# A change to a kernel

A Trainium2 kernel in raw Bass. Each change is traced through the code before it is run; then its result is given, and at the end why.

## The inputs

From the reference program:

~~~python
D_MODEL = 1024
BATCH = 1
SEQ = 512
DEPTH = 2
DA_HEADS = 4
DA_QK = 64
DA_V = 2 * DA_QK
DA_WIDTH = DA_HEADS * DA_V
ROPE_DIM = DA_QK // 4
ROPE_THETA = 500000.0
Q_BLOCK = 128
SC_WIDTH = 256
SC_CONV = 3
S5_WIDTH = 256
S5_GROUP = 16
S5_GROUPS = S5_WIDTH // S5_GROUP
S5_STATE = 64
M2_HEADS = 4
M2_HEAD_DIM = 64
M2_WIDTH = M2_HEADS * M2_HEAD_DIM
M2_GROUPS = 2
M2_STATE = 128
M2_CONV = 4
M2_CHUNK = 128
M2_XBC = M2_WIDTH + 2 * M2_GROUPS * M2_STATE
D_MIX = DA_WIDTH + SC_WIDTH + S5_WIDTH + M2_WIDTH
OFF_Q = 0
OFF_K = OFF_Q + DA_WIDTH
OFF_V = OFF_K + DA_WIDTH
OFF_SC = OFF_V + DA_WIDTH
OFF_S5 = OFF_SC + 3 * SC_WIDTH
OFF_M2Z = OFF_S5 + S5_WIDTH
OFF_M2XBC = OFF_M2Z + M2_WIDTH
OFF_M2DT = OFF_M2XBC + M2_XBC
D_PROJ = OFF_M2DT + M2_HEADS
D_FF = 2816
FFN_CONV = 3
EPS = 1e-6
kernel_name = "hybrid_parallel_heads_diffattn_shortconv_s5_ssd"
~~~

The reference program's inputs, by name, type and shape:

~~~text
x: float32 [1, 512, 1024]
ln1_g: float32 [2, 1024]
w_in: float32 [2, 1024, 3588]
qk_norm_g: float32 [2, 2, 64]
da_lambda: float32 [2, 4, 64]
subln_g: float32 [2, 128]
sc_conv_w: float32 [2, 3, 256]
s5_lam_re: float32 [2, 16, 64]
s5_lam_im: float32 [2, 16, 64]
s5_log_dt: float32 [2, 16]
s5_b_re: float32 [2, 16, 64, 16]
s5_b_im: float32 [2, 16, 64, 16]
s5_c_re: float32 [2, 16, 16, 64]
s5_c_im: float32 [2, 16, 16, 64]
s5_d: float32 [2, 256]
s5_w_glu: float32 [2, 256, 256]
s5_b_glu: float32 [2, 256]
m2_conv_w: float32 [2, 4, 768]
m2_conv_b: float32 [2, 768]
m2_dt_bias: float32 [2, 4]
m2_a_log: float32 [2, 4]
m2_d: float32 [2, 4]
m2_norm_g: float32 [2, 256]
w_out: float32 [2, 1280, 1024]
ln2_g: float32 [2, 1024]
ffn_w_gate: float32 [2, 1024, 2816]
ffn_w_up: float32 [2, 1024, 2816]
ffn_conv_w: float32 [2, 3, 2816]
ffn_w_down: float32 [2, 2816, 1024]
~~~

## The kernel

This version passes the check below. Parts that the changes do not touch are left out, as marked.

~~~python
from contextlib import ExitStack
import numpy as np
import concourse.bass as bass
from concourse import mybir
F32 = mybir.dt.float32
F32R = mybir.dt.float32r
BF16 = mybir.dt.bfloat16
ALU = mybir.AluOpType
ACT = mybir.ActivationFunctionType
AX = mybir.AxisListType.X
L = 2
D, T, P = 1024, 512, 128
KD = D // P
NQ = T // P
HEADS, QK = 4, 64
# ... lines 16 to 18 left out
SJ, SH = 8, 32
M2H, M2P = 4, 64
FF, FHALF = 22, 11
MIXA, MIXB, MIXC, MIXD = 0, 4, 6, 8
# ... lines 23 to 29 stand in the diff
NIN = 28
FINE, COARSE = 32, 16
NT = FINE + COARSE
# ... lines 33 to 57 left out
def build(nc, A):
    with ExitStack() as ctx:
        arena_end = [0]
        def sb(name, shape, dt=F32, at=None):
            size = int(np.prod(shape[1:])) * (2 if dt == BF16 else 4)
            size = -(-size // 32) * 32
            off = arena_end[0] if at is None else at
            if at is None:
                arena_end[0] += size
            offsets[name] = off
            return nc.alloc_sbuf_tensor_at(name, list(shape), dt, offset=base + off)
        def sem(name):
            return ctx.enter_context(nc.semaphore(name))
        offsets = {}
# ... lines 72 to 76 left out
        mh = sb("mh", [P, FHALF, T], F32R)
        ml = sb("ml", [P, FHALF, T], F32R)
        raw = sb("raw", [P, 2, FHALF * P])
        wh = sb("wh", [P, 2, FHALF * P], F32R)
        wl = sb("wl", [P, 2, FHALF * P], F32R)
        qk = sb("qk", [P, 8, T])
# ... lines 83 to 87 left out
        pad = sb("pad", [P, 2, 4 + T])
        G = sb("G", [P, 6, T])
# ... lines 90 to 99 stand in the diff
        def early(name, shape, dt=F32):
            t = sb(name, shape, dt, at=pre_end[0])
# ... lines 102 to 106 left out
        assert pre_end[0] <= offsets["ml"] + MIXC * T * 4
        pre_end[0] = offsets["ml"] + MIXD * T * 4
# ... lines 109 to 130 stand in the diff
        rho_all = sb("rho_all", [P, L, SJ])
        partner1 = sb("partner", [P, T], at=offsets["hst"])
# ... lines 133 to 141 left out
        bank = [ctx.enter_context(nc.psum_tensor(f"bank{b}", [P, T], F32)) for b in range(8)]
        ident, ones, tri, block1, cap = [
# ... lines 144 to 148 left out
        dve_bank = [sem(f"dve_bank{b}") for b in range(8)]
        act_bank = [sem(f"act_bank{b}") for b in range(8)]
        dve_free = [sem(f"dve_free{b}") for b in range(8)]
        act_free = [sem(f"act_free{b}") for b in range(8)]
        unit_done, unit_out, resid = sem("unit_done"), sem("unit_out"), sem("resid")
# ... lines 154 to 160 left out
        mats_full, out_done = sem("mats_full"), sem("out_done")
        dve_own, pool_own = sem("dve_own"), sem("pool_own")
        par_ready, setup_exp, setup_exp_done, phase_ready, phase_sin = [
            sem(n) for n in ("par_ready", "setup_exp", "setup_exp_done", "phase_ready", "phase_sin")]
        xh_full, sq_full, sq_free, xk_ready, rms_ready = [
            sem(n) for n in ("xh_full", "sq_full", "sq_free", "xk_ready", "rms_ready")]
        wdt_ready, dt_ready, dt_abs, dt_exp, adt_ready = [
            sem(n) for n in ("wdt_ready", "dt_ready", "dt_abs", "dt_exp", "adt_ready")]
        conv_out, xbc_silu, decay_go, decay_exp, z_silu = [
            sem(n) for n in ("conv_out", "xbc_silu", "decay_go", "decay_exp", "z_silu")]
# ... lines 171 to 178 stand in the diff
        em_full, em_high, mixed_ready = sem("em_full"), sem("em_high"), sem("mixed_ready")
        partner_in = [sem(f"partner_in{p}") for p in range(2)]
        sqk_ready, qk_rms, qk_done, v_ready = [sem(n) for n in ("sqk_ready", "qk_rms", "qk_done", "v_ready")]
        exp_go, exp_done, probs_ready, probs_turned = [
            sem(n) for n in ("exp_go", "exp_done", "probs_ready", "probs_turned")]
        head_copied, osq_ready, head_ln, onorm_done = [
            sem(n) for n in ("head_copied", "osq_ready", "head_ln", "onorm_done")]
        g_ready, g_silu, h_ready, h_high, hid_ready = [
            sem(n) for n in ("g_ready", "g_silu", "h_ready", "h_high", "hid_ready")]
        def counter():
            at = {}
            def nth(s, k=1):
                at[s.num] = at.get(s.num, 0) + k
                return at[s.num]
            return nth
        def chain(own):
            at = [0]
# ... lines 196 to 201 left out
        def unit_out_of(l, s):
            return l * (NIN + 4 * FHALF) + s + 1
        def par_of(l, name, i=0, n=1):
            return par_all[:, l, PARAMS[name][0] + i:PARAMS[name][0] + i + n]
# ... lines 206 to 215 left out
        COLS = [group[1] for group, _, _ in UNITS]
# ... lines 217 to 220 left out
        def _(sp):
# ... lines 222 to 233 left out
            sp.dma_start(par_all[:, :, :], A["par"]).then_inc(par_loaded, 16)
            for i in range(KD):
                sp.dma_start(x[:, i, :], A["x"][:, i, :]).then_inc(x_loaded[i], 16)
# ... lines 237 to 239 left out
            sp.dma_start(cst[:, :], A["cst"]).then_inc(cst_loaded, 16)
            sp.dma_start(pre[:, :, :], A["pre"]).then_inc(pre_loaded, 16)
# ... lines 242 to 260 stand in the diff
            sp.wait_ge(out_done, 16 * KD)
        @blk.gpsimd
        def _(pool):
            nth = counter()
            own, owned = chain(pool_own)
            tt = nc.gpsimd.tensor_tensor
            unit = iter(range(len(UNITS)))
            temp_free = []
            def low():
                g = next(unit)
                p, cols = g % 2, COLS[g]
                pool.wait_ge(wh_full, g + 1)
                if g >= 2:
# ... lines 274 to 313 stand in the diff
                f_re, f_im = [factors[:, i, l].unsqueeze(2).broadcast_to(cs) for i in range(2)]
                t = [G[:, 2 + i // 2, (i % 2) * SJ * SH:(i % 2 + 1) * SJ * SH].rearrange("p (a b) -> p a b", a=SJ)
# ... lines 316 to 318 left out
                tt(t[2], c_re, f_im, ALU.mult)
                own(tt(t[3], c_im, f_re, ALU.mult))
# ... lines 321 to 340 stand in the diff
        def _(pe):
            mm = nc.tensor.matmul
# ... lines 343 to 346 left out
            def claim(b, freed, k=1):
                if b in free_at:
                    pe.wait_ge(*free_at[b])
                if freed is xbc_silu:
                    raised(unit_out)
                free_at[b] = (freed, raised(freed, k))
# ... lines 353 to 395 left out
            def dt_rows():
# ... lines 397 to 401 left out
                w.then_inc(dve_bank[5], 1)
            def dt_turn():
                pe.wait_ge(dve_free[5], raised(dve_free[5], 0))
                claim(5, dve_free[5])
# ... lines 406 to 439 stand in the diff
                    claim(i, glu_full)
                    for k in range(2):
                        w = mm(bank[i][:, :], wglu[:, k, i * P:(i + 1) * P], u[:, k, :], start=(k == 0), stop=(k == 1))
                    w.then_inc(act_bank[i], 1)
# ... lines 444 to 508 left out
            def scores(n):
                h, q = n // NQ, n % NQ
                banks = (2, 3, 6, 7)[2 * (n % 2):2 * (n % 2) + 2]
                rows = [slice(QK * c, QK * c + QK) for c in range(2)]
# ... lines 513 to 546 left out
            for l in range(L):
# ... lines 548 to 556 left out
                def beside(s):
                    if s == 6:
# ... lines 559 to 569 stand in the diff
                        m2_turn(1)
# ... lines 571 to 573 left out
                    if s == 9:
                        m2_decays(0)
                        pe.wait_ge(xbc_silu, 6 * l + 6)
# ... lines 577 to 592 stand in the diff
                        s5_in(l, 0)
                    if s == 14:
                        s5_in(l, 1)
                    if 17 <= s <= 24:
# ... lines 597 to 614 stand in the diff
                        scores(n + 2)
# ... lines 616 to 643 left out
        def _(act):
            fn = nc.scalar.activation
# ... lines 646 to 648 left out
            def flat(ap):
                return ap.rearrange("p a b -> p (a b)")
            def prep(n=1):
                for _ in range(n):
                    g = next(unit)
                    p, cols = g % 2, COLS[g]
# ... lines 655 to 698 left out
            for l in range(L):
# ... lines 700 to 706 left out
                def m2_head(h):
                    act.wait_ge(logs_ready, nth(logs_ready))
                    fn(m2buf[h % 2][0], m2buf[h % 2][0], ACT.Exp)
                    fn(m2buf[h % 2][1], bank[4][:, :], ACT.Exp).then_inc(m2_exp, 1)
                def m2_square(i):
                    act.wait_ge(yz_ready, nth(yz_ready))
                    fn(xbc[:, 2 + i, :], xbc[:, i, :], ACT.Square).then_inc(m2sq_ready, 1)
# ... lines 714 to 725 stand in the diff
                    ln_exp_tables()
                def v_copy(h):
                    act.wait_ge(act_bank[4], nth(act_bank[4]))
                    fn(v[:, :, h * P:(h + 1) * P], bank[4][:, :].rearrange("p (t c) -> p t c", t=NQ),
# ... lines 730 to 735 stand in the diff
                    if s == 2:
                        act.wait_ge(dt_abs, nth(dt_abs))
                        fn(s16[:, 1, :], s16[:, 1, :], ACT.Exp, scale=-1.0).then_inc(dt_exp, 1)
                    if 3 <= s <= 8:
                        act.wait_ge(conv_out, nth(conv_out))
                        fn(xbc[:, s - 3, :], bank[unit_bank(s - 1)][:, :], ACT.Silu).then_inc(xbc_silu, 1)
# ... lines 742 to 757 left out
                    if s == 15:
                        emit(MIXB + 1, G[:, 5, :])
                        m2_square(1)
# ... lines 761 to 767 stand in the diff
                        act.wait_ge(act_bank[4], nth(act_bank[4]))
# ... lines 769 to 780 stand in the diff
                        act.wait_ge(exp_go, nth(exp_go))
                        fn(G[:, 2 * s + c, 0:w], bank[(2, 3, 6, 7)[2 * s + c]][:, 0:w], ACT.Exp,
                           bias=soft[:, s, c:c + 1], accum_out=soft[:, s, 2 + c:3 + c]).then_inc(exp_done, 1)
                def head_square():
                    act.wait_ge(head_copied, nth(head_copied))
                    fn(pad[:, 0, 4:4 + T], ssum[:, :], ACT.Square).then_inc(osq_ready, 1)
                def head_log(b):
                    act.wait_ge(act_bank[b], nth(act_bank[b]))
                    fn(rbc[:, :], bank[b][:, :], ACT.Ln, scale=1.0 / P, bias=eps).then_inc(head_ln, 1)
                def head_rms(h):
                    act.wait_ge(head_ln, l * HEADS + h + 1)
# ... lines 792 to 798 stand in the diff
                    if n > NQ and n % NQ == 3:
                        head_rms(n // NQ - 1)
                    act.wait_ge(act_bank[4], nth(act_bank[4]))
                    w = (n % NQ + 1) * P
                    fn(G[:, 4 + n % 2, 0:w], bank[4][:, 0:w], ACT.Copy).then_inc(probs_turned, 1)
                    if n == 0:
                        for i, gate in enumerate((sA, sB)):
                            act.wait_ge(act_bank[i], nth(act_bank[i]))
# ... lines 807 to 855 left out
        def _(dve):
            nth = counter()
            own, owned = chain(dve_own)
            tt, ts, stt = nc.vector.tensor_tensor, nc.vector.tensor_scalar, nc.vector.scalar_tensor_tensor
            copy = nc.vector.tensor_copy
            MUL, ADD, SUB = ALU.mult, ALU.add, ALU.subtract
            outs, sums = counter(), counter()
            freed = counter()
            def flat(ap):
                return ap.rearrange("p a b -> p (a b)")
            def after(i):
                own(i)
                dve.wait_ge(dve_own, owned())
            def low_tile(l, k, gain):
                dve.wait_ge(xh_full, nth(xh_full))
                stt(xl[:, k, :], x[:, k, :], par_of(l, gain, k), xh[:, k, :].bitcast(F32), MUL, SUB).then_inc(xk_ready, 1)
                nth(sq_full)
            def norm_tile(l, k, gain, summed):
                low_tile(l, k, gain)
                dve.wait_ge(sq_full, nth(sq_full, 0))
# ... lines 876 to 884 stand in the diff
                if bias is None:
# ... lines 886 to 977 left out
            def s5_phases(l, part):
                ph, kk, lo = [flat(t[:]) for t in phases[l]]
                shape, js = [P, SJ, NT], slice(l * SJ, (l + 1) * SJ)
# ... lines 981 to 1007 left out
            def s5_values(l):
# ... lines 1009 to 1021 left out
                tt(A_, A_, B_, ADD)
# ... lines 1023 to 1028 stand in the diff
                for l in range(L):
                    dal = pre[:, l, PRE["dal"]].rearrange("p (a b c) -> p a b c", a=2, b=2)
# ... lines 1031 to 1033 left out
            def lambda_factors():
                dve.wait_ge(late_loaded, 32)
                dve.wait_ge(lam_exp, 1)
                after(tt(mlam_all[:, :], lam2[:, :, 1], lam2[:, :, 0], SUB))
# ... lines 1038 to 1049 stand in the diff
                dve.wait_ge(dve_own, owned() - 1)
                own(tt(re, re, sn, MUL))
                dve.wait_ge(dve_own, owned() - 1)
                own(tt(im, im, sn, MUL))
                dve.wait_ge(dve_own, owned() - 1)
# ... lines 1055 to 1082 stand in the diff
                dve.wait_ge(dve_free[7], freed(dve_free[7]))
                tt(s16[:, 6, :], s16[:, 5, :], s16[:, 4, :], SUB).then_inc(decay_go, 1)
# ... lines 1085 to 1144 left out
            def sc_conv(l, i):
                dve.wait_ge(dve_own, owned())
                own(taps(G[:, 4 + i, :], i, [par_of(l, "scw", 3 * i + k) for k in range(3)]))
            def sc_gate(i):
                n = scaled(G[:, 0, :], i)
                dve.wait_ge(unit_out, n)
                tt(G[:, 4 + i, :], G[:, 0, :], G[:, 4 + i, :], MUL).then_inc(em_full, 1)
            def qk_finish(l, t):
                p, q = t % 2, qk[:, t, :]
                own(stt(q, G[:, p, :], par_of(l, "qkg", p), cosT, MUL, MUL))
                dve.wait_ge(partner_in[p], 32 * (4 * l + t // 2 + 1))
                dve.wait_ge(act_free[4], nth(act_free[4]))
                after(stt(bank[4][:, :], partner[p], par_of(l, "partg", p), bank[5][:, :], MUL, MUL))
                after(tt(bank[4][:, :], q, bank[4][:, :], ADD))
# ... lines 1159 to 1206 left out
            s5_values(0)
# ... lines 1208 to 1214 stand in the diff
                        n = scaled(pad[:, s % 2, 4:4 + T], unit_bank(s))
# ... lines 1216 to 1280 left out
                    if s == 16:
                        dve.wait_ge(m2_rms, nth(m2_rms))
# ... lines 1283 to 1289 stand in the diff
                        qk_finish(l, s - 17)
                    if s >= 24:
# ... lines 1292 to 1303 stand in the diff
                for n in range(STEPS):
# ... lines 1305 to 1309 left out
                        maxima(n + 2)
# ... lines 1311 to 1317 stand in the diff
                    if n >= NQ and n % NQ == 0:
# ... lines 1319 to 1349 left out
QK_ROWS = [(0, d) for d in PLAIN + PAIRS] + [(1, d) for d in PAIRS + PLAIN]
def constants():
# ... lines 1352 to 1356 left out
    cos, sin = np.ones((P, T)), np.zeros((P, T))
# ... lines 1358 to 1367 left out
    return c, np.stack([cos, sin], axis=1).astype(np.float32)
def layout(inp):
# ... lines 1370 to 1375 left out
    sc, s5, z, xbc, dt = 1536, 2304, 2560, 2816, 3584
    order = [w[:, :, s5:z], w[:, :, xbc:dt], w[:, :, z:xbc], w[:, :, sc + 256:sc + 512], w[:, :, sc + 512:s5],
             w[:, :, sc:sc + 256]]
    for h in range(HEADS):
        rows = np.array([h * P + c * QK + d for c, d in QK_ROWS])
# ... lines 1381 to 1403 left out
    put("s5d", tiled(inp["s5_d"]))
# ... lines 1405 to 1418 left out
    rates[:, 3 * RATES:] = np.concatenate([np.arange(FINE), FINE * np.arange(COARSE)])
    pre[:, :, PRE["dal"]] = inp["da_lambda"].reshape(1, L, 4 * QK)
# ... lines 1421 to 1439 stand in the diff
        "w_oe": units(inp["w_out"], HEADS, KEARLY), "w_ol": units(inp["w_out"], 0, HEADS),
        "w_gu": gu, "w_dn": dn, "bmat": bmat, "cmat": cmat, "wglu": wglu,
    }
def kernel(**inputs):
# ... lines 1444 to 1448 left out
    A = {k[3:]: nc.dram_tensor(k, a.shape, mybir.dt.from_np(a.dtype), kind="ExternalInput").ap()
         for k, a in arrays.items()}
    A["out"] = nc.dram_tensor("out_x", (P, KD, T), F32, kind="ExternalOutput").ap()
# ... lines 1452 to 1454 left out
~~~

## The check

Each version is built for the chip and then run in the instruction-level simulator with its race detector on. The run must end, and the outputs must be finite and agree with the reference within bounds. A version can fail by a data race, a semaphore race, a deadlock, NaN or inf, wrong values, a read of memory that it has not written, or a refusal by the build. The simulator fills memory that was never written with NaN and refuses most reads of bytes that still belong to an earlier tile. The race detector takes semaphore waits and drains, with what follows from them, as order. Queue order serves between TensorE's matmuls and transposes, except in the row-tile case below; on another engine it does not order a compute instruction's write after an earlier compute instruction's read, whatever the distance. It also counts as data races, when nothing orders them, two engines on one PSUM bank and 32-partition quadrant, reads included; two matmuls from different row tiles of one tiling mode into one bank and quadrant; and two Pool instructions in which different Q7 cores both read or both write the same 16 partitions, the cores being counted from each operand's start partition. A wait on an engine's compute instruction covers its earlier compute instructions. Most reads of SBUF or PSUM bytes last written under another tensor's name are refused, padding included.

## Change 1, to the kernel above

~~~diff
--- before.py
+++ after.py
@@ -23,7 +23,9 @@
 MIXED = 10
 KEARLY = MIXED - HEADS
 STEPS = HEADS * NQ
-TABLE_AT = [2, 5, 14, 16, 18, 20, 22, 24]
+CH, NC = 4, T // 4
+BLOCKS = 3
+GROUPS = -(-2 * SJ // BLOCKS)
 BESIDE = [3, 5, 7, 9, 11, STEPS - 1]
 HEAD_BANK = [1, 1, 0, 6]
 EPS = 1e-6
@@ -90,10 +92,17 @@
         rbc = sb("rbc", [P, T])
         ssum = sb("ssum", [P, T])
         sA, sB, sC, sD = [sb(f"s5{n}", [P, T], at=offsets["mh"] + i * T * 4) for i, n in enumerate("abcd")]
-        uswap = sb("uswap", [P, 2, T], at=offsets["mh"] + MIXC * T * 4)
-        s5im2 = sb("s5i", [P, T], at=offsets["ml"] + MIXC * T * 4)
+        powered = sb("s5_powered", [P, 2, SJ, CH, SH], at=offsets["mh"] + MIXB * T * 4)
+        y_turned = sb("s5_y", [P, 2, T], at=offsets["mh"] + MIXC * T * 4)
+        u_chunks = sb("s5_chunks", [P, SJ, NC], at=offsets["ml"] + MIXC * T * 4)
+        c_state = [sb(f"s5_states{i}", [P, SJ, CH, SH], at=offsets[n] + MIXD * T * 4) for i, n in enumerate(("ml", "mh"))]
+        kernels = sb("s5_kernels", [P, 2, 2 * CH - 1, SH], at=offsets["mh"])
+        product = sb("s5_product", [P, SJ, CH, SH], at=offsets["mh"] + 2 * T * 4)
+        b_chunk = [sb(f"s5_inputs{n}", [P, BLOCKS, P], at=offsets[t] + (p * FHALF * P + KD * P) * 4)
+                   for n, (t, p) in enumerate((t, p) for t in ("raw", "wh", "wl") for p in range(2))]
         sE, rotc, rots, s5t = [sb(f"s5{n}", [P, T], at=offsets["ml"] + i * T * 4) for i, n in enumerate("efgh")]
         ex = [sb(f"ex{i}", [P, T], at=offsets[n] + (FHALF - 1) * T * 4) for i, n in enumerate(("mh", "ml"))]
+        y_chunk = (rotc, rots)
         tab = [(rotc, rots), (ssum, ex[1])]
         m2buf = [(G[:, 1], G[:, 2]), (G[:, 3], ex[0][:, :])]
         pre_end = [offsets["ml"] + MIXB * T * 4]
@@ -109,22 +118,24 @@
         ones0 = early("ones_first", [P, P])
         phases = []
         for l in range(L):
-            pre_end[0] = (offsets["mh"] + MIXB * T * 4, offsets["qk"])[l]
+            pre_end[0] = offsets["qk"]
             phases.append([early(f"{n}{l}", [P, SJ, NT]) for n in ("phase", "turns")])
-            pre_end[0] = (offsets["mh"] + MIXD * T * 4, offsets["qk"] + 2 * T * 4)[l]
+            pre_end[0] = offsets["qk"] + 2 * T * 4
             phases[l].append(early(f"phase_low{l}", [P, SJ, NT]))
         s8 = sb("s8", [P, 16, L, SJ])
         thh = sb("thh", [P, L * SJ], F32R)
         rates = sb("rates", [P, 3 * RATES + NT])
         eps_all = sb("eps", [P, 1])
-        bmat = sb("bmat", [P, 2, 2, P])
+        bmat = sb("bmat", [P, 2, SJ, SH])
         cmat = sb("cmat", [P, L, 2, SJ * SH])
         factors = sb("factors", [P, 2, L, SJ])
         cf = sb("cf", [P, 2, SJ, SH])
+        local = [sb(f"s5_local{i}", [P, 4, P], at=offsets[n]) for i, n in enumerate(("bmat", "cf"))]
+        rho_powers = sb("rho_powers", [P, SJ, CH + 1])
+        powers = sb("powers", [P, 2, SJ, CH + 1])
         wglu = sb("wglu", [P, 2, 256])
         xds = sb("xds", [P, NQ - 1, M2H, M2P])
         s5im = sb("s5im", [P, T], at=offsets["xds"])
-        imag = (s5im, s5im2)
         hst = sb("hst", [P, NQ - 1, M2H, M2P])
         wdt = sb("wdt", [P, KD, SH], at=offsets["hst"])
         rot = sb("rot", [P, L, 2, SJ, NT])
@@ -171,8 +182,11 @@
         xbt_ready, logs_ready, m2_exp, mix_ready, mix_read = [
             sem(n) for n in ("xbt_ready", "logs_ready", "m2_exp", "mix_ready", "mix_read")]
         yz_ready, m2sq_ready, m2_rms = sem("yz_ready"), sem("m2sq_ready"), sem("m2_rms")
-        tab_full, tab_free, cf_ready, s5_scanned = sem("tab_full"), sem("tab_free"), sem("cf_ready"), sem("s5_scanned")
-        u_swapped = sem("u_swapped")
+        tab_full, cf_ready, s5_scanned = sem("tab_full"), sem("cf_ready"), sem("s5_scanned")
+        powered_ready, states_ready, b_copied, kernels_copied, local_copied, y_copied = [
+            sem(n) for n in ("powered_ready", "states_ready", "b_copied", "kernels_copied", "local_copied", "y_copied")]
+        chunked = [sem(f"u_chunked{i}") for i in range(2)]
+        y_back = [sem(f"y_back{i}") for i in range(2)]
         s5w_ready, s5w_read, s5im_ready, s5x_ready, s5x_read, s5_summed, y_ready, gelu_done, glu_full = [
             sem(n) for n in ("s5w_ready", "s5w_read", "s5im_ready", "s5x_ready", "s5x_read", "s5_summed",
                              "y_ready", "gelu_done", "glu_full")]
@@ -242,19 +256,30 @@
             for g in range(2, len(UNITS)):
                 weights(g)
                 l, s = divmod(g, len(UNITS) // L)
+                if s == 2:
+                    if l:
+                        sp.wait_ge(glu_full, 2 * l)
+                    sp.dma_start(bmat[:, :, :, :], A["bmat"][l]).then_inc(mats_full, 16)
+                    sp.dma_start(wglu[:, :, :], A["wglu"][l]).then_inc(mats_full, 16)
                 if g == 2:
                     sp.dma_start(rotary[:, :, :], A["rotary"]).then_inc(late_loaded, 16)
                     sp.dma_start(cmat[:, :, :, :], A["cmat"]).then_inc(late_loaded, 16)
-                if s == 3:
-                    if l:
-                        sp.wait_ge(glu_full, 2 * l)
-                    for dst, name in ((bmat, "bmat"), (wglu, "wglu")):
-                        flat = "p a b c -> p (a b c)" if name != "wglu" else "p a b -> p (a b)"
-                        sp.dma_start(dst[:].rearrange(flat), A[name][l]).then_inc(mats_full, 16)
                 if s == 5:
                     sp.wait_ge(unit_out, unit_out_of(l, 1))
-                    for to, of in ((0, P // 2), (P // 2, 0)):
-                        sp.dma_start(uswap[to:to + P // 2, :, :], u[of:of + P // 2, :, :]).then_inc(u_swapped, 16)
+                if 5 <= s <= 8:
+                    i = (s - 5) // 2
+                    for r in range(2 * (s - 5) % 4, 2 * (s - 5) % 4 + 2):
+                        for j in range(4):
+                            sp.dma_start(u_chunks[SH * r:SH * r + SH, 4 * i + j, :],
+                                         u[SH * j:SH * j + SH, i, (CH - 1 - r) * NC:(CH - r) * NC]).then_inc(chunked[i], 16)
+                if s in (17, 18, 21, 22):
+                    i = (s - 17) // 4
+                    if s % 4 == 1:
+                        sp.wait_ge(y_copied, 2 * l + i + 1)
+                    for t in range(2 * (s % 4 - 1), 2 * (s % 4)):
+                        for j in range(4):
+                            sp.dma_start(y_turned[SH * j:SH * j + SH, i, t * NC:(t + 1) * NC],
+                                         y_chunk[i][SH * t:SH * t + SH, j * NC:(j + 1) * NC]).then_inc(y_back[i], 16)
             for i in range(KD):
                 sp.wait_ge(resid, L * 4 * KD - KD + i + 1)
                 sp.dma_start(A["out"][:, i, :], x[:, i, :]).then_inc(out_done, 16)
@@ -274,40 +299,56 @@
                     pool.wait_ge(unit_done, g - 1)
                 tt(wl[:, p, 0:cols], raw[:, p, 0:cols], wh[:, p, 0:cols].bitcast(F32),
                    ALU.subtract).then_inc(wl_full, 1)
-            def table(l, j):
-                if j < 2:
+            def after(i):
+                own(i)
+                pool.wait_ge(pool_own, owned())
+            def table(l, i, c):
+                if i == c == 0:
                     pool.wait_ge(unit_out, unit_out_of(l, 0))
+                shape, js = [P, 4, COARSE, FINE // CH], slice(4 * i, 4 * i + 4)
+                coarse = [rot[:, l, k, js, FINE:NT].unsqueeze(3).broadcast_to(shape) for k in range(2)]
+                fine = [rot[:, l, k, js, 0:FINE:CH].unsqueeze(2).broadcast_to(shape) for k in range(2)]
+                out, t = [k[:, :].rearrange("p (j a b) -> p j a b", j=4, a=COARSE) for k in (tab[i][c], s5t)]
+                own(tt(out, coarse[c], fine[0], ALU.mult))
+                after(tt(t, coarse[1 - c], fine[1], ALU.mult))
+                w = tt(tab[i][c][:, :], tab[i][c][:, :], s5t[:, :], ALU.add if c else ALU.subtract)
+                if c:
+                    w.then_inc(tab_full, 1)
+                    pool.wait_ge(tab_full, 2 * l + i + 1)
                 else:
-                    pool.wait_ge(tab_free, l * (SJ - 2) + j - 1)
-                shape = [P, COARSE, FINE]
-                cc, sc = [rot[:, l, i, j, FINE:NT].unsqueeze(2).broadcast_to(shape) for i in range(2)]
-                cfn, sfn = [rot[:, l, i, j, 0:FINE].unsqueeze(1).broadcast_to(shape) for i in range(2)]
-                cos, sin = [t[:, :] for t in tab[j % 2]]
-                cos3, sin3, t3 = [t.rearrange("p (a b) -> p a b", a=COARSE) for t in (cos, sin, s5t[:, :])]
-                tt(cos3, cc, cfn, ALU.mult)
-                if temp_free:
-                    pool.wait_ge(*temp_free.pop())
-                own(tt(t3, sc, sfn, ALU.mult))
-                pool.wait_ge(pool_own, owned())
-                own(tt(cos, cos, s5t[:, :], ALU.subtract))
-                tt(sin3, sc, cfn, ALU.mult)
-                pool.wait_ge(pool_own, owned())
-                own(tt(t3, cc, sfn, ALU.mult))
-                pool.wait_ge(pool_own, owned())
-                tt(sin, sin, s5t[:, :], ALU.add).then_inc(tab_full, 1)
-                temp_free.append((tab_full, l * SJ + j + 1))
-            def s5_imaginary(l, j):
-                cs, sn = [t[:, :] for t in tab[j % 2]]
+                    after(w)
+            def power_terms(l, n):
+                shape, c = [P, SJ, CH, SH], n // 3
+                if n == 0:
+                    pool.wait_ge(unit_out, unit_out_of(l, 0))
+                    pool.wait_ge(mats_full, 32 * (l + 1))
+                if n % 3 == 2:
+                    tt(powered[:, c], powered[:, c], product[:], ALU.add if c else ALU.subtract).then_inc(powered_ready, 1)
+                    pool.wait_ge(powered_ready, 2 * l + c + 1)
+                    return
+                b = bmat[:, n % 3].unsqueeze(2).broadcast_to(shape)
+                a = powers[:, (c, 1 - c)[n % 3], :, 0:CH].unsqueeze(3).broadcast_to(shape)
+                after(tt((powered[:, c], product[:])[n % 3], b, a, ALU.mult))
+            def state_terms(l, n):
+                shape, c = [P, SJ, CH, SH], n // 3
+                if n % 3 == 2:
+                    tt(c_state[c][:], c_state[c][:], product[:], ALU.subtract if c else ALU.add).then_inc(states_ready, 1)
+                    pool.wait_ge(states_ready, 2 * l + c + 1)
+                    return
+                k = (c, 1 - c)[n % 3]
+                a = powers[:, n % 3, :, 1:CH + 1].unsqueeze(3).broadcast_to(shape)
+                after(tt((c_state[c][:], product[:])[n % 3], cf[:, k].unsqueeze(2).broadcast_to(shape), a, ALU.mult))
+            def s5_imaginary(l, i):
+                cs, sn = [t[:, :] for t in tab[i]]
                 pool.wait_ge(s5w_ready, nth(s5w_ready, 2))
-                if j > 1:
-                    pool.wait_ge(s5_summed, l * SJ + j - 1)
-                im = imag[j % 2][:, :]
+                if i:
+                    pool.wait_ge(s5_summed, 2 * l + i)
+                im = s5im[:, :]
                 tt(im, sB[:, :], sn, ALU.mult)
-                pool.wait_ge(*temp_free.pop())
                 tt(s5t[:, :], sD[:, :], cs, ALU.mult).then_inc(s5w_read, 1)
-                pool.wait_ge(s5w_read, l * SJ + j + 1)
+                pool.wait_ge(s5w_read, 2 * l + i + 1)
                 tt(im, im, s5t[:, :], ALU.add).then_inc(s5im_ready, 1)
-                temp_free.append((s5im_ready, l * SJ + j + 1))
+                pool.wait_ge(s5im_ready, 2 * l + i + 1)
             def output_matrix(l):
                 cs = [P, SJ, SH]
                 c_re, c_im = [cmat[:, l, i].rearrange("p (b c) -> p b c", b=SJ) for i in range(2)]
@@ -321,20 +362,33 @@
                 pool.wait_ge(pool_own, owned())
                 tt(cf[:, 0], t[0], t[1], ALU.add)
                 tt(cf[:, 1], t[2], t[3], ALU.subtract).then_inc(cf_ready, 1)
+                pool.wait_ge(cf_ready, l + 1)
             nc.gpsimd.memset(ones0[:, :], 1.0)
             nc.gpsimd.memset(eps_all[:, :], EPS).then_inc(ones_ready, 1)
             for l in range(L):
                 low()
                 for s in range(NIN - 1):
                     low()
-                    if s == 3:
+                    if s == 1:
+                        power_terms(l, 0)
+                        nc.gpsimd.memset(kernels[:, :, :, :], 0.0)
+                    if 2 <= s <= 4:
+                        for n in ((1, 2), (3,), (4, 5))[s - 2]:
+                            power_terms(l, n)
+                    if s == 5:
                         pool.wait_ge(late_loaded, 32)
                         output_matrix(l)
-                    if s in TABLE_AT:
-                        table(l, TABLE_AT.index(s))
-                    if s == 11 or s == 15 or s >= 17 and s % 2:
-                        s5_imaginary(l, 0 if s == 11 else (s - 13) // 2)
-                s5_imaginary(l, SJ - 1)
+                    if 6 <= s <= 7:
+                        table(l, 0, s - 6)
+                    if 8 <= s <= 11:
+                        for n in ((0,), (1, 2), (3,), (4, 5))[s - 8]:
+                            state_terms(l, n)
+                    if s == 11:
+                        s5_imaginary(l, 0)
+                    if 12 <= s <= 13:
+                        table(l, 1, s - 12)
+                    if s == 15:
+                        s5_imaginary(l, 1)
                 for _ in range(16 + 2 * (2 * FHALF + 8)):
                     low()
         @blk.tensor
@@ -406,34 +460,56 @@
                 for t in range(NQ):
                     w = mm(bank[5][:, t * M2H:(t + 1) * M2H], G[:, 5, t * P:(t + 1) * P], pick, start=True, stop=True)
                 w.then_inc(dve_bank[5], 1)
-            def s5_in(l, j):
-                if j == 0:
-                    pe.wait_ge(unit_out, unit_out_of(l, 1))
-                    pe.wait_ge(mats_full, 32 * (l + 1))
-                    pe.wait_ge(cf_ready, nth(cf_ready))
-                    pe.wait_ge(u_swapped, 32 * (l + 1))
-                r = SH * (j % 4)
+            def s5_inputs(l, n):
+                pe.wait_ge(powered_ready, 2 * l + (1 if n < 2 else 2))
+                claim(6, b_copied)
+                for k in range(BLOCKS * n, min(BLOCKS * (n + 1), 2 * SJ)):
+                    at = (k % BLOCKS) * P
+                    w = nc.tensor.transpose(bank[6][:, at:at + P],
+                                            powered[:, k // SJ, k % SJ].rearrange("p a b -> p (a b)"), ident)
+                w.then_inc(act_bank[6], 1)
+            def s5_kernels(l):
+                pe.wait_ge(cf_ready, nth(cf_ready))
+                claim(6, kernels_copied)
+                for i in range(2):
+                    for c in range(2):
+                        for j in range(4):
+                            w = mm(bank[6][SH * j:SH * j + SH, i * P:(i + 1) * P], cf[:, c, 4 * i + j, :],
+                                   powered[:, c, 4 * i + j].rearrange("p a b -> p (a b)"), start=(c == 0), stop=(c == 1))
+                w.then_inc(act_bank[6], 1)
+            def s5_windows(l, i):
+                pe.wait_ge(kernels_copied, l + 1)
+                if i:
+                    pe.wait_ge(states_ready, 2 * (l + 1))
+                claim(6, local_copied)
+                by_time = bank[6][:, :].rearrange("p (j t o) -> p t j o", j=4, t=CH)
+                for t in range(CH):
+                    w = nc.tensor.transpose(by_time[:, t], kernels[:, i, t:t + CH, :].rearrange("p a b -> p (a b)"), ident)
+                w.then_inc(act_bank[6], 1)
+            def s5_in(l, i):
+                pe.wait_ge(b_copied, GROUPS * (l + 1))
+                pe.wait_ge(chunked[i], 16 * 16 * (l + 1))
                 claim(2, s5x_ready)
                 claim(3, dve_free[3])
-                for c, (rows, first) in enumerate(((u, r), (uswap, (r + P // 2) % P))):
-                    at = slice(first, first + SH)
-                    mm(bank[2 + c][:, :], bmat[at, c, j // 4, :], rows[at, j // 4, :],
-                       start=True, stop=True).then_inc(dve_bank[2 + c], 1)
-            def s5_real(j):
-                r, y = SH * (j % 4), 6 + j // 4
-                if j % 4 == 0:
-                    claim(y, y_ready)
-                pe.wait_ge(s5x_ready, nth(s5x_ready))
-                mm(bank[y][r:r + SH, :], cf[:, 0, j, :], sE[:, :], start=True, stop=False).then_inc(s5x_read, 1)
-            def s5_imag(j):
-                r, y = SH * (j % 4), 6 + j // 4
-                mm(bank[y][r:r + SH, :], cf[:, 1, j, :], imag[j % 2][:, :], start=False, stop=True).then_inc(s5_summed, 1)
-            def s5_out(j):
-                if j:
-                    pe.wait_ge(s5im_ready, nth(s5im_ready))
-                s5_real(j)
-                if j:
-                    s5_imag(j - 1)
+                for c in range(2):
+                    for j in range(4):
+                        k = c * SJ + 4 * i + j
+                        w = mm(bank[2 + c][:, j * NC:(j + 1) * NC], b_chunk[k // BLOCKS][:, k % BLOCKS, :],
+                               u_chunks[:, 4 * i + j, :], start=True, stop=True)
+                    w.then_inc(dve_bank[2 + c], 1)
+            def s5_out(l, i):
+                y = 6 + i
+                claim(y, y_copied)
+                pe.wait_ge(local_copied, 2 * l + i + 1)
+                for j in range(4):
+                    mm(bank[y][:, j * NC:(j + 1) * NC], local[i][:, j, :], u_chunks[:, 4 * i + j, :], start=(j == 0), stop=False)
+                pe.wait_ge(states_ready, 2 * (l + 1))
+                for c, (state, ready, read) in enumerate(((sE, s5x_ready, s5x_read), (s5im, s5im_ready, s5_summed))):
+                    pe.wait_ge(ready, nth(ready))
+                    for j in range(4):
+                        w = mm(bank[y][:, j * NC + 1:(j + 1) * NC], c_state[c][:, 4 * i + j].rearrange("p a b -> p (a b)"),
+                               state[:, j * NC:(j + 1) * NC - 1], start=False, stop=(c == 1 and j == 3))
+                    w.then_inc(read, 1)
             def s5_glu():
                 pe.wait_ge(gelu_done, nth(gelu_done, 2))
                 for i in range(2):
@@ -559,11 +635,17 @@
                         m2_sums()
                     if s == 14:
                         m2_apply(1)
+                    if 6 <= s <= 8:
+                        s5_inputs(l, 2 * (s - 6) + 1)
+                    if s == 9:
+                        s5_windows(l, 0)
                 for s in range(2, NIN):
                     unit(unit_bank(s), KD, xh, xl, xbc_silu if 2 <= s <= 7 else unit_out,
                          within=lambda: beside(s - 1))
                     if s == 2:
                         dt_turn()
+                    if 6 <= s <= 8:
+                        s5_inputs(l, 2 * (s - 6))
                     if s == 7:
                         pe.wait_ge(xbc_silu, 6 * l + 4)
                         m2_turn(0)
@@ -577,16 +659,19 @@
                         m2_states(0)
                         m2_states(1)
                         m2_scores(0)
+                    if s == 9:
+                        s5_kernels(l)
                     if s == 10:
                         m2_states(2)
                         m2_decays(1)
+                        s5_windows(l, 1)
                     if s == 12:
                         m2_apply(0)
-                        s5_out(0)
                         m2_decays(2)
                         m2_scores(1)
                     if s == 13:
                         m2_decays(3)
+                        s5_out(l, 0)
                     if s == 16:
                         m2_norm()
                     if s == 10:
@@ -597,18 +682,13 @@
                         qk_mean(s - 17)
                     if s >= 25:
                         v_turn(l, s - 25)
-                    if s >= 16 and s % 2 == 0:
-                        s5_in(l, (s - 12) // 2)
-                    if s >= 17 and s % 2:
-                        s5_out((s - 15) // 2)
+                    if s == 17:
+                        s5_out(l, 1)
                 beside(NIN - 1)
                 pe.wait_ge(qk_done, 8 * (l + 1))
                 pe.wait_ge(mask_ready, 1)
                 scores(0)
                 v_turn(l, 3)
-                s5_out(SJ - 1)
-                pe.wait_ge(s5im_ready, nth(s5im_ready))
-                s5_imag(SJ - 1)
                 scores(1)
                 for n in range(STEPS):
                     if n + 2 < STEPS:
@@ -714,12 +794,21 @@
                 def qk_square(t):
                     act.wait_ge(unit_out, unit_out_of(l, 16 + t))
                     fn(G[:, 2, :], G[:, t % 2, :], ACT.Square).then_inc(sqk_ready, 1)
-                def s5_copy(j):
+                def s5_copy(i):
                     for k, (out, b) in enumerate(((sD, 2), (sB, 3))):
                         act.wait_ge(s5_scanned, nth(s5_scanned))
-                        if j and k == 0:
-                            act.wait_ge(s5w_read, l * SJ + j)
+                        if i and k == 0:
+                            act.wait_ge(s5w_read, 2 * l + i)
                         fn(out[:, :], bank[b][:, :], ACT.Copy).then_inc(s5w_ready, 1)
+                def s5_weights(out, cols, done):
+                    act.wait_ge(act_bank[6], nth(act_bank[6]))
+                    fn(out, cols, ACT.Copy).then_inc(done, 1)
+                def s5_inputs(n):
+                    cols = min(BLOCKS, 2 * SJ - BLOCKS * n) * P
+                    s5_weights(b_chunk[n][:].rearrange("p a b -> p (a b)")[:, 0:cols], bank[6][:, 0:cols], b_copied)
+                def y_copy(i):
+                    act.wait_ge(s5_summed, 2 * l + i + 1)
+                    fn(y_chunk[i][:, :], bank[6 + i][:, :], ACT.Copy).then_inc(y_copied, 1)
                 def gelu(i):
                     act.wait_ge(y_ready, nth(y_ready))
                     fn(u[:, i, :], u[:, i, :], ACT.Gelu_apprx_tanh).then_inc(gelu_done, 1)
@@ -730,6 +819,8 @@
                        ACT.Copy).then_inc(v_ready, 1)
                 for s in range(1, NIN):
                     prep()
+                    if s in (11, 15):
+                        s5_copy((s - 11) // 4)
                     if l == 0 and s == 5:
                         act.wait_ge(lam_go, 1)
                         fn(lam2[:, :, :], lam2[:, :, :], ACT.Exp).then_inc(lam_exp, 1)
@@ -761,7 +852,7 @@
                     if s == 16:
                         act.wait_ge(act_bank[7], nth(act_bank[7]))
                         rsqrt_mean(z[:, 0, :], 7, 2 * P, m2_rms)
-                    if s == 17:
+                    if s == 19:
                         for i in range(2):
                             emit(MIXD + i, xbc[:, 4 + i, :])
                     if 17 <= s <= 24:
@@ -769,12 +860,22 @@
                         rsqrt_mean(G[:, 3 + (s - 17) % 2, :], 4, QK, qk_rms)
                     if 16 <= s <= 23:
                         qk_square(s - 16)
-                    if s == 10 or s >= 14 and s % 2 == 0:
-                        s5_copy(0 if s == 10 else (s - 12) // 2)
+                    if 7 <= s <= 9:
+                        s5_inputs(2 * (s - 7) + 1)
+                    if 6 <= s <= 8:
+                        s5_inputs(2 * (s - 6))
+                    if s == 9:
+                        s5_weights(kernels[:, :, CH - 1:, :].rearrange("p i a b -> p i (a b)"),
+                                   bank[6][:, 0:2 * P].rearrange("p (i a) -> p i a", i=2), kernels_copied)
+                    if s == 10:
+                        for i in range(2):
+                            s5_weights(local[i][:].rearrange("p a b -> p (a b)"), bank[6][:, :], local_copied)
+                    if s in (14, 18):
+                        y_copy((s - 14) // 4)
                     if s >= 25:
                         v_copy(s - 25)
-                    if s == 23:
-                        gelu(0)
+                    if s in (20, 24):
+                        gelu((s - 20) // 4)
                 def exps(n):
                     w, s = (n % NQ + 1) * P, n % 2
                     for c in range(2):
@@ -792,7 +893,6 @@
                     fn(rbc[:, :], rbc[:, :], ACT.Exp, scale=-0.5).then_inc(onorm_done, 1)
                 v_copy(3)
                 exps(0)
-                gelu(1)
                 for n in range(STEPS):
                     if n + 1 < STEPS:
                         exps(n + 1)
@@ -876,9 +976,9 @@
                 if k:
                     dve.wait_ge(sq_free, summed - 1)
                 tt(ssum[:, :], ssum[:, :], G[:, k % 2, :], ADD).then_inc(sq_free, 1)
-            def scaled(out, b):
+            def scaled(out, b, order="p t -> p t", **sizes):
                 dve.wait_ge(unit_done, nth(unit_done))
-                tt(out, bank[b][:, :], rbc[:, :], MUL).then_inc(unit_out, 1)
+                tt(out, bank[b][:, :].rearrange(order, **sizes), rbc[:, :].rearrange(order, **sizes), MUL).then_inc(unit_out, 1)
                 return outs(unit_out)
             def taps(out, p, weights, bias=None):
                 n = len(weights)
@@ -1023,6 +1123,14 @@
                 after(tt(C_, D_, C_, SUB))
                 tt(factors[:, 0, l], A_, inv[:, l], MUL)
                 own(tt(factors[:, 1, l], C_, inv[:, l], MUL))
+                nc.vector.memset(rho_powers[:, :, 0], 1.0)
+                after(copy(rho_powers[:, :, 1], rho_all[:, l]))
+                after(tt(rho_powers[:, :, 2], rho_all[:, l], rho_all[:, l], MUL))
+                tt(rho_powers[:, :, 3], rho_powers[:, :, 2], rho_all[:, l], MUL)
+                after(tt(rho_powers[:, :, 4], rho_powers[:, :, 2], rho_powers[:, :, 2], MUL))
+                for i in range(2):
+                    w = tt(powers[:, i], rho_powers[:, :, :], rot[:, l, i, :, 0:CH + 1], MUL)
+                own(w)
             def lambdas():
                 dve.wait_ge(pre_loaded, 16)
                 copy(cbf[:, 1, :], pre[:, 0, PRE["mask"]]).then_inc(mask_ready, 1)
@@ -1038,12 +1146,12 @@
                 own(tt(mlam_all[:, :], mlam_all[:, :], pre[:, :, PRE["linit"]].rearrange("p a b -> p (a b)"), SUB))
             a5, c5, e5 = [t[:, :] for t in (sA, sC, sE)]
             def s5_scan(l, j):
-                cs, sn = [t[:, :] for t in tab[j % 2]]
+                cs, sn = [t[:, :] for t in tab[j]]
                 dve.wait_ge(tab_full, nth(tab_full))
                 dve.wait_ge(dve_bank[2], nth(dve_bank[2]))
                 dve.wait_ge(dve_bank[3], nth(dve_bank[3]))
                 if l or j:
-                    dve.wait_ge(s5x_ready, l * SJ + j)
+                    dve.wait_ge(s5x_ready, 2 * l + j)
                 re, im = bank[2][:, :], bank[3][:, :]
                 own(tt(a5, re, cs, MUL))
                 own(tt(c5, im, cs, MUL))
@@ -1055,28 +1163,25 @@
                 own(tt(re, c5, re, SUB))
                 dve.wait_ge(dve_own, owned() - 1)
                 own(tt(im, a5, im, ADD))
-                decay = rho_all[:, l, j:j + 1].broadcast_to([P, T])
-                dve.wait_ge(dve_own, owned() - 1)
-                nc.vector.tensor_tensor_scan(re, decay, re, 0.0, MUL, ADD).then_inc(s5_scanned, 1)
-                dve.wait_ge(dve_own, owned())
-                nc.vector.tensor_tensor_scan(im, decay, im, 0.0, MUL, ADD).then_inc(s5_scanned, 1)
+                for back, rows in ((1, re), (0, im)):
+                    dve.wait_ge(dve_own, owned() - back)
+                    for k in range(4):
+                        decay = rho_powers[:, 4 * j + k, CH:CH + 1].broadcast_to([P, NC])
+                        part = rows[:, k * NC:(k + 1) * NC]
+                        w = nc.vector.tensor_tensor_scan(part, decay, part, 0.0, MUL, ADD)
+                    w.then_inc(s5_scanned, 1)
             def s5_back(l, j):
-                cs, sn = [t[:, :] for t in tab[j % 2]]
+                cs, sn = [t[:, :] for t in tab[j]]
                 re, im = bank[2][:, :], bank[3][:, :]
-                dve.wait_ge(s5w_ready, 2 * (l * SJ + j + 1))
+                dve.wait_ge(s5w_ready, 2 * (2 * l + j + 1))
                 tt(a5, im, cs, MUL).then_inc(dve_free[3], 1)
-                w = tt(re, re, sn, MUL)
-                if j < SJ - 2:
-                    w.then_inc(tab_free, 1)
-                    dve.wait_ge(tab_free, l * (SJ - 2) + j + 1)
-                else:
-                    after(w)
+                after(tt(re, re, sn, MUL))
                 if j:
-                    dve.wait_ge(s5x_read, l * SJ + j)
+                    dve.wait_ge(s5x_read, 2 * l + j)
                 tt(e5, a5, re, SUB).then_inc(s5x_ready, 1)
             def s5_finish(l, i):
-                dve.wait_ge(s5_summed, l * SJ + 4 * (i + 1))
-                stt(u[:, i, :], u[:, i, :], par_of(l, "s5d", i), bank[6 + i][:, :], MUL, ADD).then_inc(y_ready, 1)
+                dve.wait_ge(y_back[i], 16 * 16 * (l + 1))
+                stt(u[:, i, :], u[:, i, :], par_of(l, "s5d", i), y_turned[:, i, :], MUL, ADD).then_inc(y_ready, 1)
             def m2_sums():
                 dve.wait_ge(dve_bank[7], nth(dve_bank[7]))
                 copy(flat(s16[:, 4:6, :]), bank[7][:, 0:32]).then_inc(dve_free[7], 1)
@@ -1208,7 +1313,7 @@
             for l in range(L):
                 dve.wait_ge(rms_ready, 2 * l + 1)
                 for i in range(2):
-                    scaled(u[:, i, :], i)
+                    scaled(u[:, i, :].rearrange("p (t c) -> p c t", t=CH), i, "p (c t) -> p c t", t=CH)
                 dt_scaled()
                 for s in range(2, NIN):
                     if 2 <= s <= 7:
@@ -1283,7 +1388,7 @@
                         for i in range(2):
                             stt(xbc[:, 4 + i, :], xbc[:, i, :], par_of(l, "m2g", i), z[:, 0, :],
                                 MUL, MUL).then_inc(em_full, 1)
-                    if s == 17:
+                    if s == 19:
                         for i in range(2):
                             emit_low(MIXD + i, xbc[:, 4 + i, :])
                     if 17 <= s <= 24:
@@ -1292,12 +1397,9 @@
                         if s >= 26:
                             dve.wait_ge(v_ready, HEADS * l + s - 25)
                         scaled(G[:, s % 2, :], s % 2)
-                    if s == 23:
-                        s5_finish(l, 0)
-                    if s >= 16:
-                        (s5_back if s % 2 else s5_scan)(l, (s - 12) // 2)
+                    if s in (20, 24):
+                        s5_finish(l, (s - 20) // 4)
                 maxima(0)
-                s5_finish(l, 1)
                 dve.wait_ge(v_ready, HEADS * (l + 1))
                 maxima(1)
                 combine(l, 0)
@@ -1311,7 +1413,9 @@
                     if n == 0:
                         for i, (gate, gated) in enumerate(((sA, sC), (sB, sD))):
                             dve.wait_ge(glu_full, nth(glu_full))
-                            tt(gated[:, :], gate[:, :], u[:, i, :], MUL).then_inc(em_full, 1)
+                            tt(gated[:, :].rearrange("p (c t) -> p t c", t=CH),
+                               *[k.rearrange("p (t c) -> p t c", t=CH) for k in (gate[:, :], u[:, i, :])],
+                               MUL).then_inc(em_full, 1)
                     if n == 1:
                         for i, gated in enumerate((sC, sD)):
                             emit_low(MIXC + i, gated[:, :])
@@ -1421,19 +1525,17 @@
     pre[:, :, PRE["linit"]] = init.reshape(1, L, 1)
     pre[:, :, PRE["mask"]] = np.where(np.arange(P)[None, :] <= np.arange(P)[:, None], 0.0, NEG)[:, None]
     constant, rotary = constants()
-    bmat = np.zeros((L, 2, 4, 2, 16, 2, 2, 64), np.float32)
+    bmat = np.zeros((L, 2, 64, 2, SJ, 2, 16), np.float32)
     cmat = np.zeros((L, 2, 64, 2, SJ, 2, 16), np.float32)
     for ci, (bn, cn) in enumerate((("s5_b_re", "s5_c_re"), ("s5_b_im", "s5_c_im"))):
-        bb = inp[bn].reshape(L, 2, 4, 2, 64, 16)
+        bb = inp[bn].reshape(L, SJ, 2, 64, 16)
         cc = inp[cn].reshape(L, SJ, 2, 16, 64)
         for g in range(2):
-            bmat[:, :, :, g, :, ci, g, :] = bb[:, :, :, g].transpose(0, 1, 2, 4, 3)
+            bmat[:, g, :, ci, :, g, :] = bb[:, :, g].transpose(0, 2, 1, 3)
             cmat[:, g, :, ci, :, g, :] = cc[:, :, g].transpose(0, 3, 1, 2)
-    bmat = bmat.transpose(0, 2, 3, 4, 5, 1, 6, 7).reshape(L, P, 2, 2 * P)
-    bmat[:, :, 1] = np.roll(bmat[:, :, 1], P // 2, axis=1)
-    bmat = bmat.reshape(L, P, 2 * 2 * P)
+    bmat = bmat.reshape(L, P, 2, SJ, SH)
     cmat = np.ascontiguousarray(cmat.reshape(L, P, 2, SJ * SH).transpose(1, 0, 2, 3))
-    wglu = inp["s5_w_glu"].reshape(L, 2, P, 256).transpose(0, 2, 1, 3).reshape(L, P, 512)
+    wglu = inp["s5_w_glu"].reshape(L, 2, P, 256).transpose(0, 2, 1, 3)
     return {
         "x": inp["x"].reshape(T, KD, P).transpose(2, 1, 0), "par": par, "pre": pre, "rates": rates, "cst": constant, "rotary": rotary,
         "w_first": w_first, "w_in": np.ascontiguousarray(w_in[:, 2:]),
~~~

### Trace

1. Hunks in order.
- Constants: CH=4, NC=128, BLOCKS=3, GROUPS=6.
- Buffers: `powered`, `y_turned`, `u_chunks`, `c_state`, `kernels`, `product` and `b_chunk` overlay mh, ml and the weight tails. Both layers' `phases` now stand at qk. `local` overlays bmat and cf. `rho_powers` and `powers` are new.
- Semaphores: `tab_free` and `u_swapped` go; powered, states, copied, chunked and y_back ones arrive.
- SP: bmat and wglu load at s=2, with chunk DMAs at 5..8 and y DMAs at 17, 18, 21, 22.
- Pool: power terms, state terms, two tables, two imaginary parts.
- PE: transposes and kernels in bank 6, inputs in banks 2 and 3, outputs in banks 6 and 7.
- ACT: evacuations, with MIXD emission moved to 19.
- DVE: chunked `u`, power tables, four scans per part, finishes at 20 and 24.
- Host: bmat layout.

2. Space. `b_chunk` starts at column 1024 and has 384 columns, ending at 1408 = FHALF*P. GROUPS=6 matches the six (tensor, p) pairs. `powered` is 2048 floats, mh slots 4..7. `y_turned` is slots 6..7. `product` is slots 2..3. `kernels` is 448 floats in slot 0. `u_chunks` is ml slots 6..7. The two `c_state` are ml and mh slots 8..9. `local` is 512 floats, as are bmat and cf. All fit.

3. Both layers' phases start at qk. Are phase0 bytes still needed when phase1 is written? The calls of `s5_phases` are left out. Likewise `powers` has no layer index, and the place of `s5_values(1)` is left out. No printed line shows a conflict; these stay unresolved.

4. Arithmetic of the input side. `u_chunks` row block r holds time phase 3-r. `powered[..., a, :]` holds B times the a-th power, so the sum is the state at chunk end. Real part: b_re*p0 - b_im*p1; imaginary: b_re*p1 + b_im*p0. Both match the indices `(c, 1 - c)[n % 3]`.

5. Output side. cf[1] is the negated imaginary part. `c_state[0]` = cf0*p0 + cf1*p1 and `c_state[1]` = cf1*p0 - cf0*p1, with powers 1..4. Both are right. Window t takes slots t..t+3 and slot 3+d holds delay d. Row a gives d = t+a-3 = t-(3-a), the right delay; negative d reads the memset zeros. The table step is 32a+4b over 16x8 = 128 chunks, as needed.

6. Time order. `u` is stored (t c), the GLU and y_turned keep it, and `gated` goes back to (c t). DMA counts: s=5 gives r 0,1, s=6 gives r 2,3, eight DMAs each, so 16 per i and 256 increments. Only the full count is awaited. For y, s=17 gives t 0,1 and s=18 gives t 2,3, again 256.

7. PSUM bits. `s5_kernels` starts each quadrant at c=0 and adds at c=1 before the next i starts, so no open group is cleared. In `s5_out` only j=0 starts. By the Trainium skill's PSUM page, that start clears the whole bank's bits, so j=1..3 overwrite and the state matmuls then add. Column 0 of each block has no state term, which is right for a zero start.

8. `product` shares slots 2..3 with sC and sD. Can DVE write `c5` while Pool runs state terms 4,5 at s=11? `s5_windows(l, 1)` has `pe.wait_ge(states_ready, 2 * (l + 1))` and stands at PE s==10 before `s5_in(l, 0)`. DVE's scan waits dve_bank[2], so it is behind it. The same wait orders ACT's write of `local[1]` over cf after Pool's reads, and PE's kernel reads precede it. `kernels` in sA is also read by that PE step before the scan.

9. Does that wait make a cycle? Pool's second states_ready comes in iteration 11 after `low()` of unit 12. That call needs wh_full 13, and presumably unit 10 finished. PE has finished unit 10 there. ACT at s==10 waits for the second `local` copy, so unit 12 must be prepared by ACT's s=10 prep. That holds if three preps precede its loop (s prepares unit s+2); with two, ACT would block. The lines before the loop (700 to 706) are left out, so the lead cannot be counted. ACT's s5_copy(0) at 11 stands after its prep and adds no stricter demand.

10. bank 6 order. PE issues n=0 after unit 6, n=1 in beside(6), n=2 after unit 7, up to n=5 in beside(8). ACT takes 0 at s=6, then 1,2, then 3,4, then 5 and kernels at s=9, then both locals at s=10. The sequences match, and each claim waits for the prior copy. b_copied reaches 6(l+1).

11. tab[0] becomes `y_chunk`. ACT's y_copy(0) waits s5_summed 2l+1. PE raised it after s5x_ready and s5im_ready, behind DVE's and Pool's last reads of rotc and rots. rots is written by y_copy(1), later still. `tab[1]` is separate, so losing `tab_free` opens nothing.

12. `s5im` now serves both parts. Pool's second write waits `s5_summed, 2 * l + i`, after PE's read. ACT's second sD and sB write waits s5w_read, whose instruction follows the sB read. sE's rewrite waits s5x_read.

13. `c_state[1]` against MIXD highs: ACT at 18 waits s5_summed 2l+2, then emits at 19. The lows come from DVE in emit_low, whose wait on the high part is left out. `y_turned` shares bytes with `powered`; its DMA waits y_copied, far behind PE's kernel reads. `local[0]` over bmat comes after Pool's last bmat read, by powered_ready. Layer 1's bmat DMA waits glu_full.

14. Operands: Pool touches only SBUF, and fp32 PSUM writes are legal. Scans read bank 2 or 3 with an SBUF decay, so one tensor input is in PSUM. The strided transpose output stays in one bank.

15. Weighing. The printed arithmetic, counts and overlays close. The riskiest access is the `c5`, `local[1]` pair over `product` and cf, closed by `pe.wait_ge(states_ready, 2 * (l + 1))`. The remaining dangers are a deadlock at ACT s=10 if its prep lead is short, and the unseen place of `s5_values(1)`. No printed line proves either, so a pass is forecast with limited confidence.

Verdict before the run: it passes the check (chance of passing: 62 in 100).

### Result

The version failed with a data race.

~~~text
RaceCondition: Single-core race (core 0)
READ(G_64) without proper synchronization with prior op WRITE(G_64) which is DVE instruction #244, but this READ is only synchronized with DVE instructions through #239.
Prior Instruction I-10341 : DVE TensorTensor wait:S[unit_done]>=17 out=[dt.float32@G_64_set:[[3072, 128], [1, 512]]] in=[dt.float32@bank0_set:[[512, 128], [1, 512]], dt.float32@rbc_65_set:[[512, 128], [1, 512]]] op=AluOpType.mult  update:S[unit_out]++1
Current Instruction I-10347 : DVE TensorScalarPtr out=[dt.float32@qk_57_set:[[4096, 128], [1, 512]]] in=[dt.float32@G_64_set:[[3072, 128], [1, 512]], dt.float32@par_all_120_set+16:[[344, 128], [1, 1]], dt.float32@rotary_122_set:[[1024, 128], [1, 512]]] op0=AluOpType.mult reverse0=False op1=AluOpType.mult reverse1=False apply_transpose=False is_tensor_scalar_addr=False is_scalar_tensor_tensor=True is_tensor_tensor_scan=False negate_second_output=False  update:S[dve_own]++1
~~~

## Trying a fix

The message pairs two DVE instructions. #244, the write waiting `unit_done` >= 17, is unit 16's `scaled` into `G[:, 0, :]` in layer 0. The reader is the first `stt` of `qk_finish(0, 0)` at s == 17; it is synchronized only through DVE #239. Its operands depend on queue order, which the detector does not take on DVE. Before the change, `s5_scan(l, 2)` stood at the end of iteration 16, and its `dve_own` waits covered that write by accident. The change deleted the `if s >= 16:` call. The reader needs its own wait on the writer's completion. `scaled` raises `unit_out`, and ACT's `qk_square` already waits for `unit_out_of(l, 16 + t)`. The same wait inside `qk_finish` covers all eight tiles in both layers, whatever stands between.

~~~diff
--- before.py
+++ after.py
@@ -1256,4 +1256,5 @@
                 tt(G[:, 4 + i, :], G[:, 0, :], G[:, 4 + i, :], MUL).then_inc(em_full, 1)
             def qk_finish(l, t):
+                dve.wait_ge(unit_out, unit_out_of(l, 16 + t))
                 p, q = t % 2, qk[:, t, :]
                 own(stt(q, G[:, p, :], par_of(l, "qkg", p), cosT, MUL, MUL))
~~~

The wait counts the exact `scaled` that wrote the tile, and that instruction is queued an iteration earlier, so no deadlock follows. Later `unit_out` increments come from the same engine, as with ACT's identical wait. No buffer or count moves. Later tiles were likely covered by the `after` calls already. What remains is a hidden second fault beyond s == 17: the moved MIXD emission, the y DMAs, or layer 1's `powers` and phases. Chance of passing: 73 in 100.

The patched version failed with a data race.

~~~text
RaceCondition: Single-core race (core 0)
WRITE(qk_57) without proper synchronization with prior op READ(xbc_59) which is DVE instruction #245, but this WRITE is only synchronized with DVE instructions through #244.
Prior Instruction I-10343 : DVE TensorScalarPtr wait:S[m2_rms]>=1 out=[dt.float32@xbc_59_set+2048:[[3072, 128], [1, 512]]] in=[dt.float32@xbc_59_set:[[3072, 128], [1, 512]], dt.float32@par_all_120_set+72:[[344, 128], [1, 1]], dt.float32@z_60_set:[[1024, 128], [1, 512]]] op0=AluOpType.mult reverse0=False op1=AluOpType.mult reverse1=False apply_transpose=False is_tensor_scalar_addr=False is_scalar_tensor_tensor=True is_tensor_tensor_scan=False negate_second_output=False  update:S[em_full]++1
[cut]
~~~

### A second try, on top of the first

The first fault is gone: the read of `G` passes, and the wait reaches exactly #244. A second fault that it hid now shows; the text is cut after the prior op. DVE #245, waiting `m2_rms` >= 1, is the first MIXD `stt` at s == 16 and reads `xbc[:, 0, :]`; `qk_57` overlays these bytes, and `qk_finish(0, 0)` writes them at s == 17. The deleted scan at the end of iteration 16 likely ordered this write too, as did the emission moved from 17 to 19. The wait must reach past both `stt`s; #246 reads slot 1. Unit 17's `scaled` likely follows them and precedes `qk_finish(0)`, since printed code after `qk_finish` scales only from s == 24. Waiting for unit 17 + t covers this; at t = 7 unit 24 is scaled later, so 23 is the cap.

~~~diff
--- before.py
+++ after.py
@@ -1256,5 +1256,5 @@
                 tt(G[:, 4 + i, :], G[:, 0, :], G[:, 4 + i, :], MUL).then_inc(em_full, 1)
             def qk_finish(l, t):
-                dve.wait_ge(unit_out, unit_out_of(l, 16 + t))
+                dve.wait_ge(unit_out, unit_out_of(l, min(17 + t, 23)))
                 p, q = t % 2, qk[:, t, :]
                 own(stt(q, G[:, p, :], par_of(l, "qkg", p), cosT, MUL, MUL))
~~~

A wait on unit 17's `scaled` covers #244, #245 and #246, since a wait on a compute instruction covers the engine's earlier compute instructions. Unit 23 still covers tile 7, so the first repair holds. If the left-out call stood after `qk_finish`, the wait would deadlock, but the printed loop tail excludes that. Slots 4 and 5 are emitted at 19 and overwritten from 21. Further hidden faults in the y path or layer 1 remain the main risk. Chance of passing: 74 in 100.

The patched version passed the check.

The pass confirms both orderings in the check; it was not run on a chip. The change stays whole, but tiles 1 to 6 also wait for a later scaling that their read does not need; `17 + t` at t = 0 and `16 + t` elsewhere would likely do. If the slots coincide as the second try assumes, the wait at t = 0 need not reach past both `stt`s: #246 reads slot 1, which tile 1 overwrites behind a wait for unit 17. The place of unit 17's `scaled` was inferred, since its lines are left out; so was the writer of `qk_57`, which the cut message does not show.

## Why change 1 failed

The old tile read and the overlay write fail by one rule, which comes from the check: on DVE, queue order gives neither a read after a write nor a write after an earlier read. Semaphore waits or drains must give both, and a wait on a DVE compute instruction covers, of DVE's own compute instructions, only that one and those before it.

Before the change, `if s >= 16: (s5_back if s % 2 else s5_scan)` supplied the order at s=16, with `dve_own` waits on operations issued after the scaling and after both MIXD products. The products follow the scaling, so a wait for the scaling alone cannot reach them. The `emit_low(MIXD + i, ...)` that stood at s=17 likely gave a second cover, through ACT's work behind those products; its body is not printed.

The Trainium skill's VectorE page says DRAIN does not make a same-engine read-after-write safe. It also measured one intervening DVE operation as removing the staleness. At least one product stands between the first pair, so harm on a chip is unclear.

The trace in hindsight. No step visited `qk_finish`. The removed `(s5_back if s % 2 else s5_scan)(l, (s - 12) // 2)` was never listed with the waits it carried for its DVE neighbours. Step 13 named the wait in `emit_low`, but only for the MIXD slots, not for what the move from 17 to 19 could uncover. Step 1 recorded the MIXD move for ACT only.

The printed body shows the first gap: `own(stt(q, G[:, p, :], ...))` comes before any wait, while ACT's `qk_square` does wait `unit_out_of(l, 16 + t)`. The second gap needed the overlay of `qk` on `xbc`, which no printed declaration shows.

Step 9's worry about ACT blocking at s=10 is answered by the patched version, which keeps that schedule. Step 3's question over `s5_values(1)` and the phases was likewise not met in that run. Step 15 ranked those two as the remaining dangers and missed both unguarded accesses. The shapes and counts of steps 2, 4, 6 and 10 recount correctly.

To carry over. When a block full of same-engine waits is deleted or moved, list each later read and each later overwrite on that engine, even in untouched helpers and overlaid buffers, and find the wait or drain that still covers the earlier access. In the check, queue order is that cover, among compute instructions, only between TensorE's matmuls and transposes, and not for two matmuls from different row tiles of one tiling mode into one bank and quadrant.
